# Index-score matmuls split into two 64-row halves, with one shared key copy and the head order and waits rearranged to suit

A Trainium2 kernel in raw Bass, reviewed for correctness before it was run.

## The reference

~~~python
import math
import jax
import jax.numpy as jnp
from jax import lax
import numpy as np
D_MODEL = 1024
BATCH = 1
SEQ = 1024
DEPTH = 2
DEC_BATCH = 1
DEC_SEQ = 32
PAST_LEN = 128
CHUNK = 64
Q_BLOCK = 128
N_GROUPS = 4
N_GROUP_HEADS = 4
GROUP_WIDTH = D_MODEL // N_GROUPS
HEAD_DIM = GROUP_WIDTH // N_GROUP_HEADS
MIX_WIDTH = N_GROUPS * GROUP_WIDTH
DIFF_DH = HEAD_DIM // 2
N_IDX_HEADS = 8
IDX_DIM = 64
TOPK_MAX = 256
T5_BUCKETS = 32
T5_MAX_DIST = 128
N_T5_HEADS = 2 * N_GROUP_HEADS
D_FF = 2816
CONV_W = 3
RMS_EPS = 1e-6
SUBLN_EPS = 1e-5
FORGET_BIAS_INIT = 3.0
PROJ_SIZES = (GROUP_WIDTH, GROUP_WIDTH, GROUP_WIDTH,
              GROUP_WIDTH, GROUP_WIDTH, GROUP_WIDTH,
              GROUP_WIDTH, GROUP_WIDTH, GROUP_WIDTH,
              N_IDX_HEADS * IDX_DIM, IDX_DIM, N_IDX_HEADS,
              GROUP_WIDTH, GROUP_WIDTH, GROUP_WIDTH,
              N_GROUP_HEADS)
PROJ_WIDTH = sum(PROJ_SIZES)
kernel_name = 'hybrid_streaming_encoder_step'
def rmsnorm(x, g, eps=RMS_EPS):
    xf = x.astype(jnp.float32)
    y = xf * lax.rsqrt(jnp.mean(xf * xf, axis=-1, keepdims=True) + eps)
    return (y * g.astype(jnp.float32)).astype(x.dtype)
def t5_bucket(rel):
    half = T5_BUCKETS // 2
    max_exact = half // 2
    base = jnp.where(rel > 0, half, 0)
    n = jnp.abs(rel)
    nf = jnp.maximum(n, 1).astype(jnp.float32)
    large = max_exact + (jnp.log(nf / max_exact) / math.log(T5_MAX_DIST / max_exact)
                         * (half - max_exact)).astype(jnp.int32)
    large = jnp.minimum(large, half - 1)
    return base + jnp.where(n < max_exact, n, large)
def split_proj(p):
    outs = []
    o = 0
    for s in PROJ_SIZES:
        outs.append(p[..., o:o + s])
        o += s
    return outs
def stack_rows(rows, i):
    return jnp.stack([r[i] for r in rows], axis=0)
def mix_block(qb, keys, lam, lam_init, subln_g, t5_table, topk):
    q_sb, q_df, q_ds, q_ix, w_ix, q_fx, c_q, pos_q = qb
    k_sb, v_sb, k_df, v_df, k_ds, v_ds, k_ix, k_fx, v_fx, c_k, pos_k = keys
    f32 = jnp.float32
    B, Tq = q_sb.shape[0], q_sb.shape[1]
    rel = pos_k[None, :] - pos_q[:, None]
    chunk_ok = (pos_k[None, :] // CHUNK) <= (pos_q[:, None] // CHUNK)
    scale = HEAD_DIM ** -0.5
    z = jnp.einsum('bqhd,bkhd->bhqk', q_sb.astype(f32), k_sb) * scale
    strict = rel < 0
    log_keep = jnp.where(strict, jax.nn.log_sigmoid(-z), 0.0)
    log_between = lax.cumsum(log_keep, axis=3, reverse=True) - log_keep
    a_sb = jnp.where(strict, jnp.exp(jax.nn.log_sigmoid(z) + log_between), 0.0)
    o_sb = jnp.einsum('bhqk,bkhd->bqhd', a_sb, v_sb)
    tab_df = t5_table[:, :N_GROUP_HEADS].astype(f32).T
    bias_df = tab_df[:, t5_bucket(rel)]
    s_df = jnp.einsum('bqhcd,bkhcd->bchqk', q_df.astype(f32), k_df) * (DIFF_DH ** -0.5) + bias_df
    p_df = jax.nn.softmax(jnp.where(chunk_ok, s_df, -jnp.inf), axis=-1)
    o_df = jnp.einsum('bhqk,bkhd->bqhd', p_df[:, 0] - lam * p_df[:, 1], v_df)
    o_df = rmsnorm(o_df, subln_g, SUBLN_EPS) * (1.0 - lam_init)
    s_ix = jax.nn.relu(jnp.einsum('bqhd,bkd->bqhk', q_ix.astype(f32), k_ix) * (IDX_DIM ** -0.5))
    score = jnp.einsum('bqh,bqhk->bqk', w_ix.astype(f32) * (N_IDX_HEADS ** -0.5), s_ix)
    score = jnp.where(chunk_ok, score, -jnp.inf)
    top_val, top_idx = lax.top_k(score, topk)
    valid = top_val > -jnp.inf
    take = jax.vmap(lambda a, i: a[i])
    k_sel = take(k_ds, top_idx)
    v_sel = take(v_ds, top_idx)
    rel_sel = pos_k[top_idx] - pos_q[None, :, None]
    tab_ds = t5_table[:, N_GROUP_HEADS:].astype(f32).T
    bias_ds = jnp.moveaxis(tab_ds[:, t5_bucket(rel_sel)], 0, 1)
    s_ds = jnp.einsum('bqhd,bqkhd->bhqk', q_ds.astype(f32), k_sel) * scale + bias_ds
    p_ds = jax.nn.softmax(jnp.where(valid[:, None], s_ds, -jnp.inf), axis=-1)
    o_ds = jnp.einsum('bhqk,bqkhd->bqhd', p_ds, v_sel)
    decay = jnp.moveaxis(c_q, -1, 1)[..., :, None] - jnp.moveaxis(c_k, -1, 1)[..., None, :]
    s_fx = jnp.einsum('bqhd,bkhd->bhqk', q_fx.astype(f32), k_fx) * scale + decay
    p_fx = jax.nn.softmax(jnp.where(rel <= 0, s_fx, -jnp.inf), axis=-1)
    o_fx = jnp.einsum('bhqk,bkhd->bqhd', p_fx, v_fx)
    return jnp.concatenate([o.reshape(B, Tq, GROUP_WIDTH) for o in (o_sb, o_df, o_ds, o_fx)], axis=-1)
def trunk_layer(x, past, lw, lam_init, t5_table):
    (g_mix, w_in, b_forget, w_out, lam_q1, lam_k1, lam_q2, lam_k2, diff_subln,
     g_ffn, w_gate, w_up, w_down, conv_w, conv_b) = lw
    (pk_sb, pv_sb, pk_df, pv_df, pk_ds, pv_ds, pk_ix, pk_fx, pv_fx, plogf, pconv) = past
    f32 = jnp.float32
    B, T, _ = x.shape
    P = pk_sb.shape[1]
    L = P + T
    topk = min(TOPK_MAX, L // 4)
    H, D = N_GROUP_HEADS, HEAD_DIM
    hn = rmsnorm(x, g_mix)
    parts = split_proj(jnp.einsum('btd,dn->btn', hn, w_in))
    hd = lambda a: a.reshape(B, T, H, D)
    q_sb, k_sb, v_sb = hd(parts[0]), hd(parts[1]), hd(parts[2])
    q_df = parts[3].reshape(B, T, H, 2, DIFF_DH)
    k_df = parts[4].reshape(B, T, H, 2, DIFF_DH)
    v_df = hd(parts[5])
    q_ds, k_ds, v_ds = hd(parts[6]), hd(parts[7]), hd(parts[8])
    q_ix = parts[9].reshape(B, T, N_IDX_HEADS, IDX_DIM)
    k_ix, w_ix = parts[10], parts[11]
    q_fx, k_fx, v_fx = hd(parts[12]), hd(parts[13]), hd(parts[14])
    logf = jax.nn.log_sigmoid(parts[15].astype(f32) + b_forget.astype(f32))
    cat = lambda old, new: jnp.concatenate([old.astype(f32), new.astype(f32)], axis=1)
    c_all = jnp.cumsum(cat(plogf, logf), axis=1)
    pos_k = jnp.arange(L, dtype=jnp.int32)
    pos_q = pos_k[P:]
    keys = (cat(pk_sb, k_sb), cat(pv_sb, v_sb), cat(pk_df, k_df), cat(pv_df, v_df),
            cat(pk_ds, k_ds), cat(pv_ds, v_ds), cat(pk_ix, k_ix), cat(pk_fx, k_fx),
            cat(pv_fx, v_fx), c_all, pos_k)
    lam = (jnp.exp(jnp.sum(lam_q1.astype(f32) * lam_k1.astype(f32)))
           - jnp.exp(jnp.sum(lam_q2.astype(f32) * lam_k2.astype(f32))) + lam_init)
    qs = (q_sb, q_df, q_ds, q_ix, w_ix, q_fx, c_all[:, P:])
    run = lambda qb: mix_block(qb, keys, lam, lam_init, diff_subln, t5_table, topk)
    if T % Q_BLOCK == 0:
        nb = T // Q_BLOCK
        blk = lambda a: jnp.moveaxis(a.reshape(B, nb, Q_BLOCK, *a.shape[2:]), 1, 0)
        out = lax.map(run, tuple(blk(a) for a in qs) + (pos_q.reshape(nb, Q_BLOCK),))
        mixed = jnp.moveaxis(out, 0, 1).reshape(B, T, MIX_WIDTH)
    else:
        mixed = run(qs + (pos_q,))
    x = x + jnp.einsum('btm,md->btd', mixed.astype(x.dtype), w_out)
    hn = rmsnorm(x, g_ffn)
    u = jnp.einsum('btd,df->btf', hn, w_gate)
    u_pad = jnp.concatenate([pconv.astype(u.dtype), u], axis=1)
    conv = conv_b
    for i in range(CONV_W):
        conv = conv + conv_w[i] * u_pad[:, i:i + T]
    hidden = jax.nn.silu(conv) * jnp.einsum('btd,df->btf', hn, w_up)
    x = x + jnp.einsum('btf,fd->btd', hidden, w_down)
    new_rows = (k_sb, v_sb, k_df, v_df, k_ds, v_ds, k_ix, k_fx, v_fx, logf, u_pad[:, T:])
    return x, new_rows
def setup_inputs(seed: int = 0) -> dict:
    key = jax.random.key(seed)
    ks = jax.random.split(key, 32)
    f32 = jnp.float32
    nrm = lambda k, shape, s=1.0: s * jax.random.normal(k, shape, f32)
    H, D = N_GROUP_HEADS, HEAD_DIM
    cshape = (DEPTH, DEC_BATCH, PAST_LEN, H, D)
    return {
        'x_prompt': nrm(ks[0], (BATCH, SEQ, D_MODEL)),
        'x_sample': nrm(ks[1], (DEC_BATCH, DEC_SEQ, D_MODEL)),
        'cache_sb_k': nrm(ks[2], cshape),
        'cache_sb_v': nrm(ks[3], cshape),
        'cache_diff_k': nrm(ks[4], (DEPTH, DEC_BATCH, PAST_LEN, H, 2, DIFF_DH)),
        'cache_diff_v': nrm(ks[5], cshape),
        'cache_dsa_k': nrm(ks[6], cshape),
        'cache_dsa_v': nrm(ks[7], cshape),
        'cache_dsa_kidx': nrm(ks[8], (DEPTH, DEC_BATCH, PAST_LEN, IDX_DIM)),
        'cache_fox_k': nrm(ks[9], cshape),
        'cache_fox_v': nrm(ks[10], cshape),
        'cache_fox_logf': jax.nn.log_sigmoid(FORGET_BIAS_INIT + nrm(ks[11], (DEPTH, DEC_BATCH, PAST_LEN, H))),
        'state_ffn_conv': nrm(ks[12], (DEPTH, DEC_BATCH, CONV_W - 1, D_FF)),
        'g_mix': 1.0 + nrm(ks[13], (DEPTH, D_MODEL), 0.02),
        'w_in': nrm(ks[14], (DEPTH, D_MODEL, PROJ_WIDTH), D_MODEL ** -0.5),
        'b_forget': FORGET_BIAS_INIT + nrm(ks[15], (DEPTH, H), 0.1),
        'w_out': nrm(ks[16], (DEPTH, MIX_WIDTH, D_MODEL), MIX_WIDTH ** -0.5),
        'lam_q1': nrm(ks[17], (DEPTH, DIFF_DH), 0.1),
        'lam_k1': nrm(ks[18], (DEPTH, DIFF_DH), 0.1),
        'lam_q2': nrm(ks[19], (DEPTH, DIFF_DH), 0.1),
        'lam_k2': nrm(ks[20], (DEPTH, DIFF_DH), 0.1),
        'diff_subln': 1.0 + nrm(ks[21], (DEPTH, HEAD_DIM), 0.02),
        'g_ffn': 1.0 + nrm(ks[22], (DEPTH, D_MODEL), 0.02),
        'w_gate': nrm(ks[23], (DEPTH, D_MODEL, D_FF), D_MODEL ** -0.5),
        'w_up': nrm(ks[24], (DEPTH, D_MODEL, D_FF), D_MODEL ** -0.5),
        'w_down': nrm(ks[25], (DEPTH, D_FF, D_MODEL), D_FF ** -0.5),
        'conv_w': nrm(ks[26], (DEPTH, CONV_W, D_FF), CONV_W ** -0.5),
        'conv_b': nrm(ks[27], (DEPTH, D_FF), 0.01),
        't5_table': nrm(ks[28], (T5_BUCKETS, N_T5_HEADS), 0.5),
        'g_final': 1.0 + nrm(ks[29], (D_MODEL,), 0.02),
    }
def reference(x_prompt, x_sample, cache_sb_k, cache_sb_v, cache_diff_k, cache_diff_v,
              cache_dsa_k, cache_dsa_v, cache_dsa_kidx, cache_fox_k, cache_fox_v, cache_fox_logf,
              state_ffn_conv, g_mix, w_in, b_forget, w_out, lam_q1, lam_k1, lam_q2, lam_k2,
              diff_subln, g_ffn, w_gate, w_up, w_down, conv_w, conv_b, t5_table, g_final):
    H, D = N_GROUP_HEADS, HEAD_DIM
    Bp = x_prompt.shape[0]
    dt = x_prompt.dtype
    empty_past = (jnp.zeros((Bp, 0, H, D), dt), jnp.zeros((Bp, 0, H, D), dt),
                  jnp.zeros((Bp, 0, H, 2, DIFF_DH), dt), jnp.zeros((Bp, 0, H, D), dt),
                  jnp.zeros((Bp, 0, H, D), dt), jnp.zeros((Bp, 0, H, D), dt),
                  jnp.zeros((Bp, 0, IDX_DIM), dt), jnp.zeros((Bp, 0, H, D), dt),
                  jnp.zeros((Bp, 0, H, D), dt), jnp.zeros((Bp, 0, H), jnp.float32),
                  jnp.zeros((Bp, CONV_W - 1, D_FF), dt))
    xp, xs = x_prompt, x_sample
    p_rows = []
    s_rows = []
    for l in range(DEPTH):
        lw = (g_mix[l], w_in[l], b_forget[l], w_out[l], lam_q1[l], lam_k1[l], lam_q2[l], lam_k2[l],
              diff_subln[l], g_ffn[l], w_gate[l], w_up[l], w_down[l], conv_w[l], conv_b[l])
        lam_init = 0.8 - 0.6 * math.exp(-0.3 * l)
        xp, rp = trunk_layer(xp, empty_past, lw, lam_init, t5_table)
        s_past = (cache_sb_k[l], cache_sb_v[l], cache_diff_k[l], cache_diff_v[l],
                  cache_dsa_k[l], cache_dsa_v[l], cache_dsa_kidx[l], cache_fox_k[l],
                  cache_fox_v[l], cache_fox_logf[l], state_ffn_conv[l])
        xs, rs = trunk_layer(xs, s_past, lw, lam_init, t5_table)
        p_rows.append(rp)
        s_rows.append(rs)
    y_prompt = rmsnorm(xp, g_final)
    y_sample = rmsnorm(xs, g_final)
    return (y_prompt, y_sample,
            stack_rows(p_rows, 0), stack_rows(p_rows, 1), stack_rows(p_rows, 2), stack_rows(p_rows, 3),
            stack_rows(p_rows, 4), stack_rows(p_rows, 5), stack_rows(p_rows, 6), stack_rows(p_rows, 7),
            stack_rows(p_rows, 8), stack_rows(p_rows, 9), stack_rows(p_rows, 10),
            stack_rows(s_rows, 0), stack_rows(s_rows, 1), stack_rows(s_rows, 2), stack_rows(s_rows, 3),
            stack_rows(s_rows, 4), stack_rows(s_rows, 5), stack_rows(s_rows, 6), stack_rows(s_rows, 7),
            stack_rows(s_rows, 8), stack_rows(s_rows, 9), stack_rows(s_rows, 10))
_drawn_inputs = setup_inputs
def setup_inputs(seed=0):
    import zlib
    import numpy as np
    out = dict(_drawn_inputs(seed))
    spreads = {}
    factors = {'lam_q1': 3.471,
     'lam_q2': 2.803,
     'lam_k2': 5.456,
     'diff_subln': 4.21,
     'conv_b': 6.68,
     'g_final': 24.592,
     'cache_fox_logf': 4.227,
     'g_ffn': 2.734}
    for name, (base, spread) in spreads.items():
        noise = np.random.default_rng([zlib.crc32(name.encode()), seed]).standard_normal(out[name].shape)
        drawn = base * np.exp(spread * noise) if base else spread * noise
        out[name] = jnp.asarray(drawn.astype(out[name].dtype))
    for name, factor in factors.items():
        out[name] = (out[name] * factor).astype(out[name].dtype)
    return out
~~~

## The kernel before

This version passed the check below.

Parts that the change does not touch are left out, as marked.

~~~python
import math
from collections import namedtuple
from contextlib import contextmanager
import numpy as np
import concourse.bass as bass
import concourse.mybir as mybir
F32 = mybir.dt.float32
F32R = mybir.dt.float32r
ACT = mybir.ActivationFunctionType
ALU = mybir.AluOpType
AX = mybir.AxisListType
QueryBlock = namedtuple("QueryBlock", "n rows keys key0 q0 strip0 tiles")
Dram = namedtuple("Dram", "bias_row strips q k")
class Memory:
    pass
class Item:
    def __init__(self, blk, end=False, st=0, h=0, t0=0, tiles=(), last=False):
        self.blk, self.end, self.st, self.h, self.t0, self.tiles = blk, end, st, h, t0, tiles
        self.first, self.last = t0 == 0, last
        self.i = self.groups = 0
P = 128
D_MODEL = 1024
DEPTH = 2
SEQ = 1024
DEC_SEQ = 32
PAST = 128
GW = 256
HD = 64
NH = 4
NIX = 8
D_FF = 2816
TOPK_PROMPT = 256
TOPK_SAMPLE = 40
RMS_EPS = 1e-6
SUBLN_EPS = 1e-5
BIG = 1e30
TAKEN = -3e38
ROUNDS_OF_8 = 8
SQUARES = 4
RELU_RING = 6
NORM_RING = 10
KC = D_MODEL // P
TOK = SEQ + DEC_SEQ
NT = SEQ // P
KEYS = SEQ + PAST + DEC_SEQ
FC = D_FF // P
PIECE = TOK // 3
BANK = 512
STRIP = 1024
NREL = STRIP + P
COL = dict(sb=0, df=3 * GW, ds=6 * GW, ix=9 * GW, fx=9 * GW + NIX * HD + HD + NIX)
WIDTH = dict(sb=3 * GW, df=3 * GW, ds=3 * GW, ix=NIX * HD + HD + NIX, fx=3 * GW + NH)
MIX = dict(sb=0, df=2, ds=4, fx=6)
W_OUT_SLOT = dict(ds=0, df=1, fx=0, sb=1)
PROJ = COL["fx"] + WIDTH["fx"]
# ... lines 56 to 63 left out
BLOCKS = query_blocks()
TILES = [(i, i * P, P) for i in range(NT)] + [(NT, SEQ, DEC_SEQ)]
C_ID, C_STRICT, C_CAUSAL, C_CHUNK, C_EPS = (i * P for i in range(5))
C_WIDTH = C_EPS + 2
def constants():
# ... lines 69 to 84 left out
    return dict(consts=c, flip=np.ascontiguousarray(np.eye(P, dtype=np.float32)[::-1]), onehot=onehot, lam_init=lam, ones_row=np.ones((1, TOK), np.float32),
                minus_row=-np.ones((1, KEYS), np.float32))
SEM0 = 110
@contextmanager
def phase(nc, *names):
    handles = [nc.alloc_semaphore(n, num=SEM0 + i) for i, n in enumerate(names)]
    yield namedtuple("Semaphores", names)(*handles)
    nc.all_engine_barrier(sems_to_clear=range(SEM0, SEM0 + len(names)))
    for h in handles:
        nc.release_semaphore(h)
# ... lines 95 to 101 left out
def place(nc):
# ... lines 103 to 107 left out
    arena = nc.alloc_sbuf_tensor("arena", [P, total], F32)
    def at(start, *shape):
        n = math.prod(shape)
        assert start + n <= total
        v = arena[:, start:start + n]
        if len(shape) == 2:
            v = v.rearrange("p (a b) -> p a b", a=shape[0])
        if len(shape) == 3:
            v = v.rearrange("p (a b c) -> p a b c", a=shape[0], b=shape[1])
        return v, start + n
    m.xT, h0 = at(0, KC, TOK)
    m.hT, _ = at(h0, KC, TOK)
    m.mix, r1 = at(r0, KC, TOK)
    m.mix_flat = arena[:, r0:r1]
    m.strips, _ = at(r1, NH, STRIP)
    m.load, e = at(r1 + NH * STRIP, 2, D_MODEL)
    m.strips2, _ = at(e, NH, STRIP)
    m.rstd, e = at(r1, TOK)
    m.sq, e = at(e, SQUARES, PIECE)
    m.rows, e = at(e, 2, P)
    m.stage_q, e = at(r0 + 4 * TOK, 2, 2 * NH * P)
    assert e <= r0 + 6 * TOK
    m.stage_k, _ = at(r0 + 7 * TOK, 2, 2, 2 * P)
    m.qixT, e = at(r1, 4, TOK)
    m.kixT, e = at(e, 2, KEYS)
    m.relu, e = at(e, RELU_RING, BANK)
    m.nat, e = at(e, 3, WIDTH["fx"])
    m.cold, e = at(e, 2, GW)
    m.crow, e = at(e, KEYS)
    m.w_group = []
    for i in range(2):
        m.w_group.append(arena[:, total - (2 - i) * w_words:total - (1 - i) * w_words])
    assert e <= total - 2 * w_words
    m.kT, m.kx, m.v, m.bias = [], [], [], []
    slot = NH * STRIP + 2 * KEYS + (NT + 2) * GW
    for i in range(2):
        o = r1 + i * slot
        v, e = at(o, NT + 2, GW)
        m.v.append(v)
        m.kT.append(at(e, 2, KEYS)[0])
        m.kx.append(at(e, NH, KEYS)[0])
        m.bias.append(at(e + 2 * KEYS, NH, STRIP)[0])
    m.soft = m.bias[1][:, 0:2, :]
    m.back = m.bias[1][:, 2:4, :]
    m.q_ring, e = at(r1 + 2 * slot, 3, 2 * NH, P)
    m.w_out = [at(e + i * 2 * D_MODEL, 2, D_MODEL)[0] for i in range(2)]
    m.prob, e = at(h0, 4, STRIP)
    m.probT, e = at(e, 3, 4, P)
    m.onat, e = at(e, 2, GW)
    m.df, e = at(e, 2, GW)
    assert e <= r0
    def own_tensor(name, dtype, start, *shape):
# ... lines 160 to 162 left out
    def split(name, start, *shape):
        return own_tensor(name, F32R, start, *shape)
    m.h_split, e = split("h_split", h0, 2, KC, TOK)
    assert e == r1
    m.norm_ring, _ = own_tensor("norm_ring", F32, r1 + TOK + SQUARES * PIECE + 2 * P, NORM_RING, PIECE)
# ... lines 168 to 173 left out
    m.gu_split, e = split("gate_up_split", e, 2, 2, 2 * KC * P)
    m.u, e = at(e, TOK + 4)
    m.conv, e = at(e, TOK + 2)
    def sb(name, *shape):
        return nc.alloc_sbuf_tensor(name, list(shape), F32)
# ... lines 179 to 184 left out
    m.tailT = sb("conv_tail_rows", 4 * FC, P)
    m.wix = sb("index_weights", P, NT + 1, NIX)
    m.forget = sb("forget_rows", P, NT + 2, NH)
    m.forget_t = sb("forget_temps", P, 2, NT + 1, NH)
# ... lines 189 to 198 left out
    m.ps = nc.alloc_psum_tensor("psum", [P, 8 * BANK], F32)
# ... lines 200 to 326 left out
def stage_norm(nc, m, gain0, load=None, split=False, params=None, product_of=None):
    names = ["squared", "chunk_added", "summed", "stepped", "ready", "scaled", "high", "low", "next_in", "rows_in", "small_in", "turned",
             "kept", "exp_done", "steps", "product_done", "added"]
    with phase(nc, *names) as s, nc.Block() as block:
        @block.sync
        def _(sp):
            if params:
                load_params(sp, m, *params, s.rows_in, s.small_in)
            if load:
                sp.wait_ge(s.next_in, load(sp, s.next_in))
        @block.scalar
        def _(act):
# ... lines 339 to 351 left out
            for p in range(3):
                cols = slice(p * PIECE, (p + 1) * PIECE)
                for c in range(KC):
# ... lines 355 to 357 left out
                    if product_of:
                        act.wait_ge(s.added, p * KC + c + 1)
                    nc.scalar.activation(m.sq[:, i % SQUARES, :] if c else m.rstd[:, cols], m.xT[:, c, cols], ACT.Square
                                         ).then_inc(s.squared, 1)
# ... lines 362 to 377 left out
        def _(pe):
            def product(p):
                for c in range(KC):
                    n = p * KC + c
                    if n >= 5:
                        pe.wait_ge(s.added, n - 4)
                    product_piece(nc, m, product_of, c * 3 + p, bank(m, 3 + n % 5)).then_inc(s.product_done, 1)
            if product_of:
                product(0)
            for p in range(3):
# ... lines 388 to 390 left out
                nc.tensor.matmul(bank(m, p)[:, 0:PIECE], m.ones[:, :], m.rstd[:, p * PIECE:(p + 1) * PIECE],
                                 start=True, stop=True).then_inc(s.summed, 1)
                if params and p == 0:
                    pe.wait_ge(s.rows_in, 80)
# ... lines 395 to 398 left out
        def _(dve):
# ... lines 400 to 421 left out
            def add_product(p):
                for c in range(KC):
                    n = p * KC + c
                    x = m.xT[:, c, p * PIECE:(p + 1) * PIECE]
                    dve.wait_ge(s.product_done, n + 1)
                    nc.vector.tensor_tensor(x, x, bank(m, 3 + n % 5)[:, 0:PIECE], ALU.add).then_inc(s.added, 1)
            def piece_of_xT(p):
                if product_of:
# ... lines 430 to 435 left out
            for p in range(3):
                cols = slice(p * PIECE, (p + 1) * PIECE)
                if p == 1:
                    piece_of_xT(2)
# ... lines 440 to 462 left out
    sp.dma_start(rb[0:2 * FC, :], a["state_ffn_conv"][l, 0].rearrange("r (j p) -> (r j) p", p=P)).then_inc(rows_in, 16)
    sp.dma_start(rb[2 * FC:2 * FC + KC, :], a["g_mix"][l].rearrange("(c p) -> c p", p=P)).then_inc(rows_in, 16)
    sp.dma_start(rb[2 * FC + KC:2 * FC + 2 * KC, :], a["g_ffn"][l].rearrange("(c p) -> c p", p=P)).then_inc(rows_in, 16)
    for i, name in enumerate(("lam_q1", "lam_k1", "lam_q2", "lam_k2")):
        sp.dma_start(m.lamv[:, i, :], a[name][l].partition_broadcast(P)).then_inc(small_in, 16)
    sp.dma_start(m.lam0[:, :], a["lam_init"][l].partition_broadcast(P)).then_inc(small_in, 16)
    sp.dma_start(m.subln[:, :], a["diff_subln"][l].partition_broadcast(P)).then_inc(small_in, 16)
    sp.dma_start(m.bias4[:, :], a["b_forget"][l].partition_broadcast(P)).then_inc(small_in, 16)
def load_w_in(m, a, l, g, slot):
    def load(sp, sem):
        w = m.w_group[slot][:, 0:KC * WIDTH[g]].rearrange("p (c n) -> p c n", c=KC)
        src = a["w_in"][l].rearrange("(c p) n -> p c n", p=P)
        for c in range(0, KC, 2):
            sp.dma_start(w[:, c:c + 2, :], src[:, c:c + 2, COL[g]:COL[g] + WIDTH[g]]).then_inc(sem, 16)
        return 16 * KC // 2
    return load
def stage_project_index(nc, m, a, l, load):
    n_w = WIDTH["ix"]
    w = m.w_group[0][:, 0:KC * n_w].rearrange("p (c n) -> p c n", c=KC)
    k0 = NIX * HD
    names = ["proj_done", "nat_ready", "weights_kept", "turned", "kept", "stored0", "stored1", "stored2",
             "cache_in", "next_in", "zeroed"]
    with phase(nc, *names) as s, nc.Block() as block:
        stored = [s.stored0, s.stored1, s.stored2]
        @block.sync
        def _(sp):
            for r in range(2):
                sp.dma_start(m.cold[:, 0, r * HD:(r + 1) * HD], a["cache_dsa_kidx"][l, 0]).then_inc(s.cache_in, 16)
            n_next = load(sp, s.next_in)
            for i, c0, n in TILES:
                sp.wait_ge(s.nat_ready, i + 1)
                dst = a["p_dsa_kidx"][l, 0, c0:c0 + n, :] if i < NT else a["s_dsa_kidx"][l, 0]
                sp.dma_start(dst, m.nat[0:n, i % 3, k0:k0 + HD]).then_inc(stored[i % 3], 16)
            for r in range(3):
                sp.wait_ge(stored[r], 16 * 3)
            sp.wait_ge(s.next_in, n_next)
        @block.tensor
        def _(pe):
            def turn(i, src, n):
                if i >= 2:
                    pe.wait_ge(s.kept, i - 1)
                for j in (range(5) if i <= NT else [4]):
                    o = (4 + 2 * (i % 2)) * BANK + j * P
                    col = j * P if i <= NT else 0
                    ins = nc.tensor.transpose(m.ps[:, o:o + n], src[0:n, col:col + P], m.ident[0:n, 0:n])
                ins.then_inc(s.turned, 1)
            for i, c0, n in TILES:
                if i >= 2:
                    pe.wait_ge(s.nat_ready, i - 1)
                for c in range(KC):
                    for n0, n1 in ((0, BANK), (BANK, n_w)):
                        o = (i % 2) * 2 * BANK
                        ins = nc.tensor.matmul(m.ps[0:n, o + n0:o + n1], m.hT[:, c, c0:c0 + n], w[:, c, n0:n1],
                                               start=(c == 0), stop=(c == KC - 1))
                ins.then_inc(s.proj_done, 1)
                if i >= 1:
                    pe.wait_ge(s.nat_ready, i)
                    turn(i - 1, m.nat[:, (i - 1) % 3, :], TILES[i - 1][2])
            pe.wait_ge(s.nat_ready, NT + 1)
            turn(NT, m.nat[:, NT % 3, :], DEC_SEQ)
            pe.wait_ge(s.cache_in, 32)
            turn(NT + 1, m.cold[:, 0, :], P)
        @block.scalar
        def _(act):
            for i, c0, n in TILES:
                act.wait_ge(s.proj_done, i + 1)
                if i >= 3:
                    act.wait_ge(s.turned, i - 2)
                    act.wait_ge(s.weights_kept, i - 2)
                    act.wait_ge(stored[i % 3], 16 * (i // 3))
                o = (i % 2) * 2 * BANK
                nc.scalar.copy(m.nat[0:n, i % 3, k0 + HD:n_w + HD], m.ps[0:n, o + k0:o + n_w])
                nc.scalar.copy(m.nat[0:n, i % 3, 0:k0 + HD], m.ps[0:n, o:o + k0 + HD]).then_inc(s.nat_ready, 1)
        @block.gpsimd
        def _(pool):
            nc.gpsimd.memset(m.kixT[:, :, :], 0.0).then_inc(s.zeroed, 1)
        @block.vector
        def _(dve):
            def keep(i, n):
                dve.wait_ge(s.turned, i + 1)
                t = bank(m, 4 + 2 * (i % 2), 2).rearrange("p (j n) -> p j n", n=P)
                kcol = i * P if i < NT else (SEQ + PAST if i == NT else SEQ)
                if i <= NT:
                    nc.vector.tensor_copy(m.qixT[:, :, i * P:i * P + n], t[:, 0:4, 0:n])
                for r in range(2):
                    ins = nc.vector.tensor_copy(m.kixT[64 * r:64 * r + 64, r, kcol:kcol + n], t[64 * r:64 * r + 64, 4, 0:n])
                ins.then_inc(s.kept, 1)
            dve.wait_ge(s.zeroed, 1)
            for i, c0, n in TILES:
                dve.wait_ge(s.nat_ready, i + 1)
                nc.vector.tensor_scalar(m.wix[0:n, i, :], m.nat[0:n, i % 3, k0 + 2 * HD:n_w + HD], NIX ** -0.5, None,
                                        ALU.mult).then_inc(s.weights_kept, 1)
                if i >= 1:
                    keep(i - 1, P)
            keep(NT, DEC_SEQ)
            keep(NT + 1, P)
def taken_rows(m):
    out, o = {}, 0
    for blk in BLOCKS:
        if blk.n == NT:
            out[blk.n] = m.mix[:, 6, 0:blk.keys]
        elif blk.keys > TOPK_PROMPT:
            out[blk.n] = m.mix_flat[:, o:o + blk.keys]
            o += blk.keys
    assert o <= 4 * TOK
    return out
GROUP_ORDER = ["fx", "ds", "df", "sb"]
GROUP_ROW = dict(sb=0, df=1, ds=2, fx=3)
GATES_BLOCK = 5
def projection_plan(blocks):
    tiles, jobs, plan = [], [], []
    for gi, g in enumerate(GROUP_ORDER):
        for i, c0, n in TILES:
            tiles.append((gi, g, i, c0, n))
    waiting, due, begun = list(blocks), 0.0, False
    for t, (gi, g, i, c0, n) in enumerate(tiles):
        if waiting and not begun and t >= due - 1:
            plan.append(("score", (waiting[0], 0)))
            begun = True
        while waiting and t >= due:
            blk = waiting.pop(0)
            if blk.n == GATES_BLOCK:
                plan.append(("gates", blk))
            plan.append(("score", (blk, 1)))
            begun = False
            rounds = (TOPK_PROMPT if blk.n < NT else TOPK_SAMPLE) / TOPK_PROMPT
            due = max(due, t) + rounds * (blk.keys + 70) / 147
            if waiting and t >= due - 1:
                plan.append(("score", (waiting[0], 0)))
                begun = True
        plan.append(("tile", t))
        if t:
            before = tiles[t - 1]
            jobs.append((t - 1,) + before)
            plan.append(("turn", len(jobs) - 1))
            if before[2] == NT:
                jobs.append((None, before[0], before[1], NT + 1, 0, P))
                plan.append(("turn", len(jobs) - 1))
    for blk in waiting:
        plan += [("score", (blk, part)) for part in range(begun, 2)]
        begun = False
    last = tiles[-1]
    jobs.append((len(tiles) - 1,) + last)
    plan.append(("turn", len(jobs) - 1))
    jobs.append((None, last[0], last[1], NT + 1, 0, P))
    plan.append(("turn", len(jobs) - 1))
    return tiles, jobs, plan
def stage_project_select(nc, m, a, l, d, outs, caches, load):
    rows = taken_rows(m)
    tiles, jobs, plan = projection_plan([b for b in BLOCKS[-1:] + BLOCKS[:-1] if b.n in rows])
    units = {}
    n_units = 0
    for what, x in plan:
        if what == "score" and x[1] == 0:
            blk = x[0]
            units[blk.n] = []
            for h in range(NIX):
                for k0 in range(0, blk.keys, BANK):
                    units[blk.n].append((n_units, h, k0, min(k0 + BANK, blk.keys)))
                    n_units += 1
    def units_of(blk, part):
        return units[blk.n][RELU_RING:] if part else units[blk.n][:RELU_RING]
    per_group = len(TILES)
    n_jobs = per_group + 1
    names = ["w_in0", "w_in1", "cache_in0", "cache_in1", "proj_done", "nat_ready", "turned", "kept",
             "stored0", "stored1", "stored2", "staged0", "staged1", "cleared", "gates_kept",
             "scored", "relu_done", "added", "dve_steps", "act_steps", "softened", "logf_done", "logf_turned",
             "scanned", "cache_gates_in", "spread", "next_in"]
    with phase(nc, *names) as s, nc.Block() as block:
        w_in, cache_in = [s.w_in0, s.w_in1], [s.cache_in0, s.cache_in1]
        stored, staged = [s.stored0, s.stored1, s.stored2], [s.staged0, s.staged1]
        def w_of(gi):
            g = GROUP_ORDER[gi]
            return m.w_group[(gi + 1) % 2][:, 0:KC * WIDTH[g]].rearrange("p (c n) -> p c n", c=KC)
        def staged_before(k):
            return sum(1 if jobs[j][0] is None else 2 for j in range(k % 2, k, 2))
        def scratch_k_cols(i, n):
            c = i * P if i < NT else (SEQ + PAST if i == NT else SEQ)
            return slice(c, c + n)
        @block.sync
        def _(sp):
            def load_cold(gi):
                sp.dma_start(m.cold[:, gi % 2, :], caches[GROUP_ORDER[gi]][0][l, 0]).then_inc(cache_in[gi % 2], 16)
            def spread_gates():
                sp.wait_ge(s.logf_done, 1)
# ... lines 648 to 650 left out
                for h in range(NH):
                    e = 64 * (1 - h % 2)
                    q, k = d.q[GROUP_ROW["fx"]], d.k[GROUP_ROW["fx"]]
                    sp.dma_start(q[e:e + 1, h, 0:SEQ], m.crow[h:h + 1, 0:SEQ]).then_inc(s.spread, 16)
                    sp.dma_start(q[e:e + 1, h, SEQ:TOK], m.crow[h:h + 1, SEQ + PAST:KEYS]).then_inc(s.spread, 16)
                    sp.dma_start(q[e + 1:e + 2, h, :], a["ones_row"][:, 0:TOK]).then_inc(s.spread, 16)
                    sp.dma_start(k[e:e + 1, h, :], a["minus_row"][:, 0:KEYS]).then_inc(s.spread, 16)
                    sp.dma_start(k[e + 1:e + 2, h, :], m.crow[h:h + 1, :]).then_inc(s.spread, 16)
            load_w_in(m, a, l, GROUP_ORDER[1], 0)(sp, w_in[1])
# ... lines 660 to 662 left out
            for k, (t, gi, g, i, c0, n) in enumerate(jobs):
# ... lines 664 to 667 left out
                if k == len(jobs) - 4:
                    sp.wait_ge(s.added, n_units)
                    for r in range(3):
                        sp.wait_ge(stored[r], 32 * len(range(r, 2 * per_group, 3)))
                    n_next = load(sp, s.next_in)
                if t is not None:
                    sp.wait_ge(s.nat_ready, t + 1)
# ... lines 675 to 689 left out
                if t is None and gi + 2 < len(GROUP_ORDER):
                    load_cold(gi + 2)
            sp.wait_ge(s.next_in, n_next)
            for r in range(3):
                sp.wait_ge(stored[r], 32 * len(range(r, len(tiles), 3)))
# ... lines 695 to 698 left out
        def _(pe):
            def tile(t):
# ... lines 701 to 703 left out
                if i == 0 and gi > 0:
                    pe.wait_ge(w_in[gi % 2], 64 * ((gi + 1) // 2))
                w, n_w, o = w_of(gi), WIDTH[g], (t % 2) * 2 * BANK
                for c in range(KC):
                    for n0, n1 in ((0, BANK), (BANK, n_w)):
                        ins = nc.tensor.matmul(m.ps[0:n, o + n0:o + n1], m.hT[:, c, c0:c0 + n], w[:, c, n0:n1],
                                               start=(c == 0), stop=(c == KC - 1))
                ins.then_inc(s.proj_done, 1)
            def turn(k):
                t, gi, g, i, c0, n = jobs[k]
                if k >= 2:
                    pe.wait_ge(s.kept, k - 1)
                if t is None:
                    pe.wait_ge(cache_in[gi % 2], 16 * (gi // 2 + 1))
                    src, first = m.cold[:, gi % 2, :], 2
                else:
                    pe.wait_ge(s.nat_ready, t + 1)
                    src, first = m.nat[:, t % 3, :], 0
                for j in range(first, 4):
                    ins = nc.tensor.transpose(bank(m, 4 + k % 2)[:, j * P:j * P + n],
                                              src[0:n, (j - first) * P:(j - first + 1) * P], m.ident[0:n, 0:n])
                ins.then_inc(s.turned, 1)
            def score(blk_part):
                blk, part = blk_part
                for x, h, k0, k1 in units_of(blk, part):
                    if x >= 2:
                        pe.wait_ge(s.relu_done, x - 1)
                    nc.tensor.matmul(bank(m, 6 + x % 2)[0:blk.rows, 0:k1 - k0],
                                     m.qixT[:, h // 2, blk.q0:blk.q0 + blk.rows],
                                     m.kixT[:, h % 2, blk.key0 + k0:blk.key0 + k1], start=True, stop=True
                                     ).then_inc(s.scored, 1)
            def gates(blk):
                pe.wait_ge(s.relu_done, units_of(blk, 0)[-1][0] + 1)
                pe.wait_ge(s.logf_done, 1)
                pe.wait_ge(s.cache_gates_in, 16)
                prompt = [(i, n, c0) for i, c0, n in TILES[:NT]]
                sample = [(NT + 1, P, 0), (NT, DEC_SEQ, PAST)]
                for k, parts in enumerate((prompt, sample)):
                    if k:
                        pe.wait_ge(s.scanned, 1)
                    for slot, n, col in parts:
                        ins = nc.tensor.transpose(bank(m, 6, 2)[0:NH, col:col + n], m.forget[0:n, slot, :], m.ident[0:n, 0:n])
                    ins.then_inc(s.logf_turned, 1)
                pe.wait_ge(s.scanned, 2)
            for what, x in plan:
                {"tile": tile, "turn": turn, "score": score, "gates": gates}[what](x)
        @block.scalar
        def _(act):
            def tile(t):
                gi, g, i, c0, n = tiles[t]
                act.wait_ge(s.proj_done, t + 1)
                if t >= 3:
                    act.wait_ge(s.turned, 1 + next(k for k, j in enumerate(jobs) if j[0] == t - 3))
                    act.wait_ge(stored[t % 3], 32 * (t // 3))
                    if tiles[t - 3][1] == "fx":
                        act.wait_ge(s.gates_kept, t - 2)
                o = (t % 2) * 2 * BANK
                nc.scalar.copy(m.nat[0:n, t % 3, 0:WIDTH[g]], m.ps[0:n, o:o + WIDTH[g]]).then_inc(s.nat_ready, 1)
            def turn(k):
# ... lines 763 to 790 left out
            def score(blk_part):
                blk, part = blk_part
                for x, h, k0, k1 in units_of(blk, part):
                    act.wait_ge(s.scored, x + 1)
                    if x >= RELU_RING:
                        act.wait_ge(s.added, x - RELU_RING + 1)
                    nc.scalar.activation(m.relu[0:blk.rows, x % RELU_RING, 0:k1 - k0], bank(m, 6 + x % 2)[0:blk.rows, 0:k1 - k0],
                                         ACT.Relu, scale=HD ** -0.5).then_inc(s.relu_done, 1)
            act.preload_act_table_set("natural_log_exp_and_others")
            for what, x in plan:
                if what != "gates":
                    {"tile": tile, "turn": turn, "score": score}[what](x)
        @block.gpsimd
        def _(pool):
            nc.gpsimd.memset(m.forget_t[:, 0, NT, :], 0.0)
            for gi, g in enumerate(GROUP_ORDER):
                if gi:
                    for k in (gi * n_jobs, gi * n_jobs + 1):
                        pool.wait_ge(staged[k % 2], 16 * staged_before(k))
                nc.gpsimd.memset(m.stage_k[:, :, :, :], 0.0)
                nc.gpsimd.memset(m.stage_q[:, :, :], 0.0).then_inc(s.cleared, 1)
                if g == "fx":
                    for t, (gi_, g_, i, c0, n) in enumerate(tiles[:per_group]):
                        pool.wait_ge(s.nat_ready, t + 1)
                        nc.gpsimd.tensor_tensor(m.forget_t[0:n, 0, i, :], m.nat[0:n, t % 3, 3 * GW:WIDTH["fx"]],
                                                m.bias4[0:n, :], ALU.add).then_inc(s.gates_kept, 1)
        @block.vector
        def _(dve):
            own = Chain(dve, s.dve_steps)
            def gates():
                dve.wait_ge(s.softened, 1)
                nc.vector.scalar_tensor_tensor(out=m.forget[:, 0:NT + 1, :], in0=m.forget_t[:, 0], scalar=0.0,
                                               in1=m.forget_t[:, 1], op0=ALU.min, op1=ALU.subtract).then_inc(s.logf_done, 1)
                for k, (c0, c1) in enumerate(((0, SEQ), (SEQ, KEYS))):
                    dve.wait_ge(s.logf_turned, k + 1)
                    nc.vector.tensor_tensor_scan(out=m.crow[0:NH, c0:c1], data0=m.ones[0:NH, 0:1].to_broadcast([NH, c1 - c0]),
                                                 data1=bank(m, 6, 2)[0:NH, 0:c1 - c0], initial=0.0, op0=ALU.mult, op1=ALU.add
                                                 ).then_inc(s.scanned, 1)
            for blk in [x[0] for what, x in plan if what == "score" and x[1] == 0]:
                if blk.n == GATES_BLOCK:
                    gates()
                score = rows[blk.n][0:blk.rows, :]
                parts = len(units[blk.n]) // NIX
                for x, h, k0, k1 in units[blk.n]:
                    dve.wait_ge(s.relu_done, x + 1)
                    if h:
                        dve.wait_ge(s.added, x - parts + 1)
                    wh = m.wix[0:blk.rows, blk.n, h:h + 1]
                    src, dst = m.relu[0:blk.rows, x % RELU_RING, 0:k1 - k0], score[:, k0:k1]
                    if h == 0:
                        nc.vector.tensor_scalar(dst, src, wh, None, ALU.mult).then_inc(s.added, 1)
                    else:
                        nc.vector.scalar_tensor_tensor(out=dst, in0=src, scalar=wh, in1=dst,
                                                       op0=ALU.mult, op1=ALU.add).then_inc(s.added, 1)
                dve.wait_ge(s.added, units[blk.n][-1][0] + 1)
                if blk.n < NT:
                    v = score[:, blk.keys - P:blk.keys]
                    own(nc.vector.tensor_tensor(v, v, m.c[:, C_CHUNK:C_CHUNK + P], ALU.subtract))
                for _ in range((TOPK_PROMPT if blk.n < NT else TOPK_SAMPLE) // ROUNDS_OF_8):
                    own(nc.vector.max(m.top[0:blk.rows, :], score))
                    own(nc.vector.match_replace(out=score, in_to_replace=m.top[0:blk.rows, :], in_values=score,
                                                imm_value=TAKEN))
                own(nc.vector.tensor_scalar(score, score, TAKEN / 2, BIG, ALU.is_gt, ALU.mult))
def schedule(maps):
    steps = [(blk, h) for blk in BLOCKS for h in range(maps)]
    items, due = [], []
    for st, (blk, h) in enumerate(steps):
        for t0 in range(0, len(blk.tiles), 4):
            items.append(Item(blk, st=st, h=h, t0=t0, tiles=blk.tiles[t0:t0 + 4], last=t0 + 4 >= len(blk.tiles)))
            due = [(n - 1, e) for n, e in due]
            if due and due[0][0] == 0:
                items.append(due.pop(0)[1])
        if h == maps - 1:
            due.append((3, Item(blk, end=True)))
    items += [e for _, e in due]
    g = 0
# ... lines 867 to 886 left out
def fill_plan(items, n_steps):
    small = NH * sum(blk.keys <= BANK for blk in BLOCKS[:-1])
    plan = {-1: 2}
    for it in items:
# ... lines 891 to 897 left out
def stage_attend(nc, m, d, g, slot, load, product_of=None):
# ... lines 899 to 916 left out
    with phase(nc, *names) as s, nc.Block() as block:
# ... lines 918 to 937 left out
        def _(sp):
            def load_q(j):
                blk = BLOCKS[j]
                sp.dma_start(m.q_ring[:, j % 3, 0:n_maps, 0:blk.rows],
                             d.q[GROUP_ROW[g], :, 0:n_maps, blk.q0:blk.q0 + blk.rows]).then_inc(q_in[j % 3], 16)
            load_q(0)
            load_q(1)
            load_q(2)
            n = load(sp, s.next_in)
            for j in range(3, len(BLOCKS)):
                sp.wait_ge(s.scored, n_maps * (j - 2))
                load_q(j)
            sp.wait_ge(s.next_in, n)
        @block.tensor
        def _(pe):
            def qk(x):
# ... lines 954 to 956 left out
                if product_of and blk.keys > BANK:
                    pe.wait_ge(s.added, early)
                if x >= 2:
                    pe.wait_ge(scores_free, x - 1)
# ... lines 961 to 986 left out
            def fill(i):
                for n in pieces_at(i):
                    if n == early:
                        pe.wait_ge(scores_free, (len(steps) - NH) * per)
                    if n >= 2:
                        pe.wait_ge(s.added, n - 1)
                    product_piece(nc, m, [product_of], n, product_bank(n)).then_inc(s.product_done, 1)
            for x in range(3 if sbk else 2 * per):
# ... lines 995 to 1034 left out
        def copy_item(eng, op, it, sem):
# ... lines 1036 to 1038 left out
            if it.end:
                op(m.mix[:, MIX[g]:MIX[g] + 2, it.blk.q0:it.blk.q0 + n], src[:, 0:2, 0:n]).then_inc(sem, 1)
                return
            if it.groups >= 3:
# ... lines 1043 to 1102 left out
        def _(dve):
# ... lines 1104 to 1107 left out
            def score_map(st, x):
# ... lines 1109 to 1124 left out
                elif fx:
                    nc.vector.tensor_reduce(out=low, in_=z, axis=AX.X, op=ALU.min).then_inc(s.dve_scored, 1)
                else:
                    bias = m.bias[slot][0:n, h, blk.strip0:blk.strip0 + blk.keys]
# ... lines 1129 to 1131 left out
                    nc.vector.tensor_tensor_reduce(out=p, in0=z, in1=bias, scale=1.0, scalar=3e38, op0=ALU.add,
                                                   op1=ALU.min, accum_out=low).then_inc(s.dve_scored, 1)
            def combine(st):
                blk, h = steps[st]
# ... lines 1136 to 1174 left out
            def add_pieces(i):
                for n in pieces_at(i):
                    c, p = divmod(n, 3)
                    x = m.xT[:, c, p * PIECE:(p + 1) * PIECE]
                    dve.wait_ge(s.product_done, n + 1)
                    nc.vector.tensor_tensor(x, x, product_bank(n)[:, 0:PIECE], ALU.add).then_inc(s.added, 1)
            score(0)
            if not sbk:
# ... lines 1183 to 1207 left out
def stage_feed_forward(nc, m, a, l, tail_outs):
    GAP = SEQ + 2
    N_CONV = GAP + DEC_SEQ
    OUT = 3 * KC
# ... lines 1212 to 1232 left out
    with phase(nc, *names) as s, nc.Block() as block:
# ... lines 1234 to 1255 left out
        def _(pe):
# ... lines 1257 to 1265 left out
            def down_products(j):
# ... lines 1267 to 1270 left out
                for n in range(OUT):
                    c, p = divmod(n, 3)
                    if not (is_(j, 1) and n < 3):
                        pe.wait_ge(s.added, (j - 1) * OUT + n - 2)
                    three_passes(bank(m, down_bank[p])[:, 0:PIECE], [m.down_split[:, i, c * P:(c + 1) * P] for i in range(2)],
                                 [m.hid_split[:, i, p * PIECE:(p + 1) * PIECE] for i in range(2)], True, True
# ... lines 1277 to 1330 left out
        def _(dve):
# ... lines 1332 to 1352 left out
            def add_down(j):
                for n in range(OUT):
                    c, p = divmod(n, 3)
                    dve.wait_ge(s.down_done, (j - 1) * OUT + n + 1)
                    x = m.xT[:, c, p * PIECE:(p + 1) * PIECE]
                    nc.vector.tensor_tensor(x, x, bank(m, down_bank[p])[:, 0:PIECE], ALU.add).then_inc(s.added, 1)
            def chunk(j, u):
                if not is_(j, 0):
# ... lines 1361 to 1381 left out
        @block.gpsimd
        def _(pool):
            def ends(j, u):
                if not is_(j, 0):
                    pool.wait_ge(s.conv_steps, j * 3)
                state = m.parB[:, 0:2 * FC].rearrange("p (r j) -> p r j", r=2)
                tail = m.tail[:, :, :, :]
                nc.gpsimd.tensor_copy(m.u[:, GAP:GAP + 2], state[:, :, bass.ds(j, 1)].rearrange("p r j -> p (r j)")
                                      ).then_inc(s.state_set, 1)
                pool.wait_ge(s.gate_kept, j * 3 + 3)
                nc.gpsimd.tensor_copy(tail[:, 0, :, bass.ds(j, 1)].rearrange("p r j -> p (r j)"), m.u[:, SEQ:SEQ + 2])
                nc.gpsimd.tensor_copy(tail[:, 1, :, bass.ds(j, 1)].rearrange("p r j -> p (r j)"),
# ... lines 1394 to 1429 left out
def build(nc, a):
    m = place(nc)
    def scratch(name, *shape):
        return nc.dram_tensor(name, list(shape), F32, kind="Internal").ap()
# ... lines 1434 to 1455 left out
    with nc.Fori(0, DEPTH) as l:
        stage_norm(nc, m, 2 * FC, load_w_in(m, a, l, "ix", 0), params=(a, l))
        stage_project_index(nc, m, a, l, load_w_in(m, a, l, GROUP_ORDER[0], 1))
        stage_project_select(nc, m, a, l, d, outs, caches, load_group("ds", 0, l))
        def loads(*parts):
            return lambda sp, sem: sum(part(sp, sem) for part in parts)
        stage_attend(nc, m, d, "ds", 0, loads(load_group("df", 1, l), load_w_out(m, a, l, "ds")))
# ... lines 1463 to 1469 left out
_INS = ["x_prompt", "x_sample", "cache_sb_k", "cache_sb_v", "cache_diff_k", "cache_diff_v", "cache_dsa_k", "cache_dsa_v",
# ... lines 1471 to 1483 left out
def kernel(**inputs):
# ... lines 1485 to 1492 left out
    for name, x in given.items():
        arrays[f"in_{name}"] = x
        a[name] = nc.dram_tensor(f"in_{name}", x.shape, _mybir.dt.from_np(x.dtype), kind="ExternalInput").ap()
    for name, shape in _outputs():
        a[name] = nc.dram_tensor(f"out_{name}", shape, _mybir.dt.float32, kind="ExternalOutput").ap()
# ... lines 1498 to 1501 left out
~~~

## The change

The indexer's 64-dimension heads no longer contract over 128 partitions against a half-zero key copy. `kixT` keeps the keys once per partition half, and each head's matmul reads only its own half. Heads are issued in even and odd pairs, so the two row halves of the array can work side by side into banks 6 and 7. This drops the zero fill and its semaphore, saves `KEYS` words per partition, and adapts the PE and DVE waits to the new unit order.

~~~diff
--- before.py
+++ after.py
@@ -128,9 +128,9 @@
     m.stage_q, e = at(r0 + 4 * TOK, 2, 2 * NH * P)
     assert e <= r0 + 6 * TOK
     m.stage_k, _ = at(r0 + 7 * TOK, 2, 2, 2 * P)
     m.qixT, e = at(r1, 4, TOK)
-    m.kixT, e = at(e, 2, KEYS)
+    m.kixT, e = at(e, KEYS)
     m.relu, e = at(e, RELU_RING, BANK)
     m.nat, e = at(e, 3, WIDTH["fx"])
     m.cold, e = at(e, 2, GW)
     m.crow, e = at(e, KEYS)
@@ -480,9 +480,9 @@
     n_w = WIDTH["ix"]
     w = m.w_group[0][:, 0:KC * n_w].rearrange("p (c n) -> p c n", c=KC)
     k0 = NIX * HD
     names = ["proj_done", "nat_ready", "weights_kept", "turned", "kept", "stored0", "stored1", "stored2",
-             "cache_in", "next_in", "zeroed"]
+             "cache_in", "next_in"]
     with phase(nc, *names) as s, nc.Block() as block:
         stored = [s.stored0, s.stored1, s.stored2]
         @block.sync
         def _(sp):
@@ -532,11 +532,8 @@
                     act.wait_ge(stored[i % 3], 16 * (i // 3))
                 o = (i % 2) * 2 * BANK
                 nc.scalar.copy(m.nat[0:n, i % 3, k0 + HD:n_w + HD], m.ps[0:n, o + k0:o + n_w])
                 nc.scalar.copy(m.nat[0:n, i % 3, 0:k0 + HD], m.ps[0:n, o:o + k0 + HD]).then_inc(s.nat_ready, 1)
-        @block.gpsimd
-        def _(pool):
-            nc.gpsimd.memset(m.kixT[:, :, :], 0.0).then_inc(s.zeroed, 1)
         @block.vector
         def _(dve):
             def keep(i, n):
                 dve.wait_ge(s.turned, i + 1)
@@ -544,11 +541,10 @@
                 kcol = i * P if i < NT else (SEQ + PAST if i == NT else SEQ)
                 if i <= NT:
                     nc.vector.tensor_copy(m.qixT[:, :, i * P:i * P + n], t[:, 0:4, 0:n])
                 for r in range(2):
-                    ins = nc.vector.tensor_copy(m.kixT[64 * r:64 * r + 64, r, kcol:kcol + n], t[64 * r:64 * r + 64, 4, 0:n])
+                    ins = nc.vector.tensor_copy(m.kixT[64 * r:64 * r + 64, kcol:kcol + n], t[64 * r:64 * r + 64, 4, 0:n])
                 ins.then_inc(s.kept, 1)
-            dve.wait_ge(s.zeroed, 1)
             for i, c0, n in TILES:
                 dve.wait_ge(s.nat_ready, i + 1)
                 nc.vector.tensor_scalar(m.wix[0:n, i, :], m.nat[0:n, i % 3, k0 + 2 * HD:n_w + HD], NIX ** -0.5, None,
                                         ALU.mult).then_inc(s.weights_kept, 1)
@@ -615,12 +611,13 @@
     for what, x in plan:
         if what == "score" and x[1] == 0:
             blk = x[0]
             units[blk.n] = []
-            for h in range(NIX):
+            for h0 in range(0, NIX, 2):
                 for k0 in range(0, blk.keys, BANK):
-                    units[blk.n].append((n_units, h, k0, min(k0 + BANK, blk.keys)))
-                    n_units += 1
+                    for h in (h0, h0 + 1):
+                        units[blk.n].append((n_units, h, k0, min(k0 + BANK, blk.keys)))
+                        n_units += 1
     def units_of(blk, part):
         return units[blk.n][RELU_RING:] if part else units[blk.n][:RELU_RING]
     per_group = len(TILES)
     n_jobs = per_group + 1
@@ -725,13 +722,14 @@
                 ins.then_inc(s.turned, 1)
             def score(blk_part):
                 blk, part = blk_part
                 for x, h, k0, k1 in units_of(blk, part):
-                    if x >= 2:
-                        pe.wait_ge(s.relu_done, x - 1)
+                    if x >= 2 and h % 2 == 0:
+                        pe.wait_ge(s.relu_done, x)
+                    half = slice(64 * (h % 2), 64 * (h % 2) + 64)
                     nc.tensor.matmul(bank(m, 6 + x % 2)[0:blk.rows, 0:k1 - k0],
-                                     m.qixT[:, h // 2, blk.q0:blk.q0 + blk.rows],
-                                     m.kixT[:, h % 2, blk.key0 + k0:blk.key0 + k1], start=True, stop=True
+                                     m.qixT[half, h // 2, blk.q0:blk.q0 + blk.rows],
+                                     m.kixT[half, blk.key0 + k0:blk.key0 + k1], start=True, stop=True
                                      ).then_inc(s.scored, 1)
             def gates(blk):
                 pe.wait_ge(s.relu_done, units_of(blk, 0)[-1][0] + 1)
                 pe.wait_ge(s.logf_done, 1)
@@ -833,9 +831,10 @@
                 parts = len(units[blk.n]) // NIX
                 for x, h, k0, k1 in units[blk.n]:
                     dve.wait_ge(s.relu_done, x + 1)
                     if h:
-                        dve.wait_ge(s.added, x - parts + 1)
+                        before = x - 1 if h % 2 else x - 2 * parts + 1
+                        dve.wait_ge(s.added, before + 1)
                     wh = m.wix[0:blk.rows, blk.n, h:h + 1]
                     src, dst = m.relu[0:blk.rows, x % RELU_RING, 0:k1 - k0], score[:, k0:k1]
                     if h == 0:
                         nc.vector.tensor_scalar(dst, src, wh, None, ALU.mult).then_inc(s.added, 1)
~~~

## The check

The check is the build for the chip, then a run in the instruction-level simulator with its race detector on. The run must end, and the outputs must be finite and agree with the reference within bounds. The ways it can end:

A. it passes
B. a data race: two accesses to the same memory (SBUF, PSUM or DRAM) that nothing orders, a PSUM bank conflict among them
C. a semaphore race: a wait that different increments can meet, or an increment or clear that is not ordered with a wait and can change what the wait sees
D. deadlock or hang: instructions wait on each other for ever, whether the build finds the cycle, the simulator stops, or the run times out
E. NaN or inf turns up in an output or on the way
F. wrong values: finite, but they differ from the reference by more than the check allows
G. a read of memory that was never written or still holds another tile's data, or an access out of bounds
H. the build refuses the kernel: no space, an operand or instruction that the hardware rules do not allow, or a check of the builder such as low-precision accumulation
I. the chip stops the program with an error

## The review, before the run

**Key layout.** `nat` holds the key columns twice, at `k0` and `k0 + HD`, and `cold` gets the cached keys twice. Transpose 4 therefore puts the keys in partitions 0–63 and again in 64–127. The two `keep` copies fill both halves of `kixT[..., kcol:kcol+n]`, and the eight prompt tiles, the cache and the decode tile cover all 1184 columns. No zeros are read any more, so dropping the memset and `zeroed` is sound. `qixT` holds even heads in the low half and odd heads in the high half, which matches `half`.

**PSUM banks 6 and 7.** Each pair adds two units, so `x % 2 == h % 2`, and the split at `RELU_RING` = 6 never cuts a pair. An even unit waits `relu_done >= x`, so every earlier read of both banks is finished. The odd unit needs only unit x−2, which that wait covers. The Trainium skill's PSUM page forbids different row tiles in one bank at the same time; here the two halves go to different banks. `gates` still waits for the last relu of part 0 before it uses both banks.

**DVE order.** With 2·parts units per pair, the previous writer of a span is x−1 for an odd head and x − 2·parts + 1 for an even one. `before + 1` is the right count for parts = 1 and for parts = 2. The relu ring wait still goes by x and holds.

**Deadlock.** The stricter PE wait needs relu x−1, which ACT reaches earlier in the same plan order and which needs only older `added` counts. No cycle appears.

**Numerics.** Only products with zero disappear.

**Arena addresses.** This is the place that deserves the least trust. Shrinking `kixT` moves `relu`, `nat`, `cold` and `crow` down by 1184 words. In words from `r1`:

- `qixT` 0–4224, `kixT` 4224–5408, `relu` 5408–8480.
- `nat` 8480–10796, in slots of 772. It used to start at 9664.
- `cold` 10796–11308, `crow` 11308–12492.

Attention slot 0 also begins at `r1`. Its size is `NH * STRIP + 2 * KEYS + (NT + 2) * GW` = 4096 + 2368 + 2560 = 9024. `v` takes 0–2560, `kT` 2560–4928 and `bias[0]` 4928–9024.

Before the change, `nat` lay wholly past 9024. Now `nat[:, 0, 0:544]` shares words 8480–9024 with `bias[0][:, 3, 480:1024]`. The assert after `crow` checks only the upper end.

`stage_project_select` receives `load_group("ds", 0, l)` and starts it early, at `k == len(jobs) - 4`. With 40 jobs that is k = 36, tile t = 33, and 33 % 3 = 0 is exactly the overlapped slot.

The guard waits `s.added` for all units, which frees `relu`, `qixT` and `kixT`. It then waits for the stores of the first 18 tiles only. Nothing waits for tile 33's copy into `nat` slot 0, its transposes or its stores.

ACT's copy for tile 33 waits for `proj_done`, for tile 30's transpose and for tile 30's stores. None of these orders it against the bias DMA. PE then reads the slot in `turn`, and SP later stores K and V from the same words. The skill's DMA page says two DMAs through one engine are not ordered, so issuing the store after the load does not help.

The body of `load_group` is not shown. However, the ds score map reads `m.bias[slot][0:n, h, ...]` for all four heads, and no other load precedes that stage. The strip must therefore arrive in this load. The race detector should see overlapping writes to the arena in the first layer, before any values are compared.

`cold` and `crow` still lie beyond 9024, so they are clear of slot 0. The weight slots sit at the arena's end.

Chances: A 7%, B 85%, C 1%, D 1%, E 1%, F 3%, G 1%, H 1%, I 0%.

Forecast: B

## The result

The version failed with a data race.

~~~text
RaceCondition: Single-core race (core 0)
READ(arena) without proper synchronization with prior op WRITE(arena) that updates next_in to 32, but this READ only waited on next_in >= 0. Both are SDMA packets (numbered per (queue, engine) ring, over the whole run, in the order their producers registered them): prior is packets on HWDGE queue of SP (qSPDynamicHW) engines 0,1,2,3,4,5,6,7,8,9,10,11,12,13,14,15 (#231 on engine 0); current is packets on HWDGE queue of SP (qSPDynamicHW) engines 0,1,2,3,4,5,6,7,8,9,10,11,12,13,14,15 (#235 on engine 0): same ring (engine 0), but no packet from #231 up to (not including) #235 carries DMB, and a bi [cut]
Prior Instruction I-1421 :  SP DMACopy out=[dt.float32@arena_set+30272:[[51648, 128], [1, 4096]]] in=[dt.float32@bias_strips_set+524288:[[4096, 128], [1, 4096]]] queue=qSPDynamicHW mode=Copy oob_is_err=True cce_op=AluOpType.bypass single_packet=False ant_dge_precooked=True  update:S[next_in]+=16
Current Instruction I-1426 :  SP DMACopy wait:S[nat_ready]>=34 out=[dt.float32@out_p_sb_k_set:R[SP_tmp_1163][[256, 128], [1, 256]], R64[SP_bcreg1_lo:SP_bcreg1_hi]] in=[dt.float32@arena_set+34080:[[51648, 128], [1, 256]], R64[SP_bcreg1_lo:SP_bcreg1_hi]] queue=qSPDynamicHW mode=Copy oob_is_err=True cce_op=AluOpType.bypass single_packet=False ant_dge_precooked=True  update:S[stored0]+=16
~~~

## The repair

A later version passed the same check. Against the failing version:

~~~diff
--- before.py
+++ after.py
@@ -123,19 +123,20 @@
     m.load, e = at(r1 + NH * STRIP, 2, D_MODEL)
     m.strips2, _ = at(e, NH, STRIP)
     m.rstd, e = at(r1, TOK)
     m.sq, e = at(e, SQUARES, PIECE)
     m.rows, e = at(e, 2, P)
     m.stage_q, e = at(r0 + 4 * TOK, 2, 2 * NH * P)
     assert e <= r0 + 6 * TOK
     m.stage_k, _ = at(r0 + 7 * TOK, 2, 2, 2 * P)
     m.qixT, e = at(r1, 4, TOK)
-    m.kixT, e = at(e, KEYS)
+    m.kixT, _ = at(e, KEYS)
+    e += 2 * KEYS
     m.relu, e = at(e, RELU_RING, BANK)
     m.nat, e = at(e, 3, WIDTH["fx"])
     m.cold, e = at(e, 2, GW)
     m.crow, e = at(e, KEYS)
     m.w_group = []
     for i in range(2):
         m.w_group.append(arena[:, total - (2 - i) * w_words:total - (1 - i) * w_words])
     assert e <= total - 2 * w_words
     m.kT, m.kx, m.v, m.bias = [], [], [], []
~~~

## Why

**The fault.** The line `m.kixT, e = at(e, KEYS)` saves `KEYS` = 1184 words and moves the four regions chained after it, `relu`, `nat`, `cold` and `crow`, down by that much. One of those regions, `nat`, then overlaps the bias strips of attention slot 0.

Offsets in words per partition, from `r1`:

- `bias[0]` follows `v` (2560) and `kT` (2368), so it covers 4928–9024.
- `nat` used to start at 9664. It now starts at 4224 + 1184 + 3072 = 8480, and slot 0 covers 8480–9252.
- They share 8480–9024.

The message gives the same numbers. The assert `e == r1` after `h_split` makes `r1` = 8448 + 16896 = 25344.

- The prior write starts at `arena_set+30272`, which is `r1` + 4928, for 4096 words. That is all of `bias[0]`.
- The current read starts at `arena_set+34080`, which is `r1` + 8736, for 256 words. That is `nat` slot 0, columns 256–511.

**The order of events.** There are 40 jobs, so `if k == len(jobs) - 4:` holds at k = 36. Groups have ten jobs each, so this is the seventh job of group `sb`, with t = 27 + 6 = 33 and slot 33 % 3 = 0.

In that trip SP first runs `n_next = load(sp, s.next_in)`. It then runs `sp.wait_ge(s.nat_ready, t + 1)`, the `nat_ready>=34` of the message, and stores the K columns to `p_sb_k`. The only wait on `next_in` shown on SP comes after the loop. The store therefore reads words that the bias DMA may still be writing, which the tool states as `only waited on next_in >= 0`.

The guard before the load does not help. `s.added` frees `qixT`, `kixT` and `relu`. The `stored` waits cover the first 18 tiles, the groups `fx` and `ds`. That was enough while slot 0 did not reach `nat`.

**The repair.** Its only change is `m.kixT, _ = at(e, KEYS)` followed by `e += 2 * KEYS`. The smaller `kixT` stays, but `relu` starts again at 4224 + 2368 = 6592 and `nat` at 9664, beyond 9024. `relu` ends at 9664 and still crosses the slot, but the `s.added` wait covers it.

This cures the fault: the bias load and `nat` no longer share a byte, so nothing needs ordering. The price is 1184 unused words, which gives back the saving. No wait changed, so the early load still depends on these addresses.

The half-height matmuls, the pairing of heads, the PE and DVE counts and the removal of the memset all remain in the version that passed. They are not part of the fault.

**Not settled.** Only one pair is reported, and its message is cut. The V store of tile 33 shares 32 words with the bias (8992–9024), and PE's transposes read columns 0–511 of the same slot; no run shows whether these would be flagged too. ACT's copy of tile 33 waits for nothing of the load in the lines shown, but some of SP's lines before the load are left out, so whether that copy was ordered before the load is open.

## On a chip

It could do harm: if the bias strip lands before the store reads, bias words go out as K rows in `p_sb_k`, and if ACT's copy lands after the strip, which the lines shown leave open, part of head 3's bias for group `ds` is overwritten. The Trainium skill's page "DMA: Bandwidth & Descriptors" says that two DMAs through the same engine are not ordered, so their place on one queue is no protection; the overlap itself rests on the code and on the tool's addresses. No run on a chip is shown.

## The review in hindsight

The review was right, in letter and in mechanism. The deciding step was to recompute every offset after the smaller `kixT` and compare it with the layout of the next stage, which starts at the same `r1`: "Now `nat[:, 0, 0:544]` shares words 8480–9024 with `bias[0][:, 3, 480:1024]`." It then counted `len(jobs) - 4` out to tile 33 and slot 0. The message confirms all of it: the bias write at `r1` + 4928, the read inside slot 0, and `nat_ready>=34`.

It also noted that the `stored` waits stop at 18 tiles and that issuing the store after the load on one queue orders nothing. That is the reported pair exactly.

One statement went further than the code allowed: "Nothing waits for tile 33's copy into `nat` slot 0, its transposes or its stores." Some of SP's lines before the load are left out, and they could order the copy before it. The message proves the claim only for the K store. The review also expected the detector to see "overlapping writes to the arena in the first layer"; the reported pair is a write and a read, and the message does not name the layer. The forecast did not depend on the rest.

## What to carry to other kernels

When a buffer in a hand-laid arena shrinks or grows, recompute the address of everything placed after it and compare it with every other layout of the same words, above all that of a stage whose loads start early. An assert on the upper end of the arena does not see such an overlap. For each early load, list the bytes it writes and check that its waits cover every buffer now living there. Two DMAs on one HWDGE queue still need a semaphore wait between them if the later one reads or writes bytes that the earlier one writes.
